# Filler matmuls on the tensor engine around the router, the first gather and the last scatter of each layer

A Trainium2 kernel in raw Bass, reviewed for correctness before it was run.

## The reference

~~~python
import math
import jax
import jax.numpy as jnp
from jax import lax
import numpy as np
D_MODEL = 2048
BATCH = 1
SEQ = 256
DEPTH = 2
MIX_WIDTH = D_MODEL
SWA_WIDTH = MIX_WIDTH // 2
DN_WIDTH = MIX_WIDTH - SWA_WIDTH
HEAD_DIM = 64
N_Q_HEADS = SWA_WIDTH // HEAD_DIM
KV_GROUP = 8
N_KV_HEADS = N_Q_HEADS // KV_GROUP
WINDOW = 128
BLOCK = 128
ROPE_THETA = 10000.0
DN_HEAD_DIM = 128
DN_HEADS = DN_WIDTH // DN_HEAD_DIM
CONV_WIDTH = 4
CHUNK = 64
N_EXPERTS = 16
N_GROUPS = 4
EXPERTS_PER_GROUP = N_EXPERTS // N_GROUPS
TOP_K = 2
D_EXPERT = D_MODEL // 4
ALPHA = (2 * DEPTH) ** 0.25
BETA_INIT = (8 * DEPTH) ** -0.25
LN_EPS = 1e-5
RMS_EPS = 1e-6
SWA_KV_DIM = N_KV_HEADS * HEAD_DIM
DN_QKV_DIM = 3 * DN_WIDTH
PROJ_SIZES = (SWA_WIDTH, SWA_KV_DIM, SWA_KV_DIM, DN_QKV_DIM, DN_WIDTH, DN_HEADS, DN_HEADS)
PROJ_DIM = sum(PROJ_SIZES)
kernel_name = "hymba_swa_sink_gdn_grouped_moe_deepnorm"
def layer_norm(x, g, b):
    xf = x.astype(jnp.float32)
    mu = jnp.mean(xf, axis=-1, keepdims=True)
    xc = xf - mu
    var = jnp.mean(xc * xc, axis=-1, keepdims=True)
    return (xc * lax.rsqrt(var + LN_EPS) * g.astype(jnp.float32) + b.astype(jnp.float32)).astype(x.dtype)
def rope_tables(positions):
    inv_freq = 1.0 / (ROPE_THETA ** (jnp.arange(0, HEAD_DIM, 2, dtype=jnp.float32) / HEAD_DIM))
    ang = positions.astype(jnp.float32)[..., None] * inv_freq
    return jnp.cos(ang), jnp.sin(ang)
def apply_rope(x, cos, sin):
    xf = x.astype(jnp.float32)
    x1, x2 = jnp.split(xf, 2, axis=-1)
    c = cos[:, :, None, :]
    s = sin[:, :, None, :]
    return jnp.concatenate([x1 * c - x2 * s, x2 * c + x1 * s], axis=-1).astype(x.dtype)
def sliding_window_attention(q, k, v, sinks):
    B, S = q.shape[0], q.shape[1]
    nb = S // BLOCK
    qb = q.reshape(B, nb, BLOCK, N_KV_HEADS, KV_GROUP, HEAD_DIM)
    pad = ((0, 0), (BLOCK, 0), (0, 0), (0, 0))
    kp = jnp.pad(k, pad).reshape(B, nb + 1, BLOCK, N_KV_HEADS, HEAD_DIM)
    vp = jnp.pad(v, pad).reshape(B, nb + 1, BLOCK, N_KV_HEADS, HEAD_DIM)
    kb = jnp.concatenate([kp[:, :-1], kp[:, 1:]], axis=2)
    vb = jnp.concatenate([vp[:, :-1], vp[:, 1:]], axis=2)
    s = jnp.einsum('bnqhgd,bnkhd->bnhgqk', qb, kb).astype(jnp.float32) * (HEAD_DIM ** -0.5)
    qpos = jnp.arange(BLOCK)[:, None] + BLOCK
    kpos = jnp.arange(2 * BLOCK)[None, :]
    rel = qpos - kpos
    band = (rel >= 0) & (rel < WINDOW)
    not_pad = (jnp.arange(nb)[:, None, None] > 0) | (kpos >= BLOCK)[None]
    valid = band[None] & not_pad
    s = jnp.where(valid[None, :, None, None], s, -jnp.inf)
    sink = jnp.broadcast_to(
        sinks.astype(jnp.float32).reshape(N_KV_HEADS, KV_GROUP)[None, None, :, :, None, None],
        s.shape[:-1] + (1,))
    p = jax.nn.softmax(jnp.concatenate([s, sink], axis=-1), axis=-1)[..., :-1]
    o = jnp.einsum('bnhgqk,bnkhd->bnqhgd', p.astype(v.dtype), vb)
    return o.reshape(B, S, N_Q_HEADS * HEAD_DIM)
def causal_depthwise_conv(x, w):
    C = x.shape[-1]
    return lax.conv_general_dilated(
        x, w[:, None, :].astype(x.dtype), window_strides=(1,),
        padding=[(CONV_WIDTH - 1, 0)], dimension_numbers=('NWC', 'WIO', 'NWC'),
        feature_group_count=C)
def l2norm(x):
    return x * lax.rsqrt(jnp.sum(x * x, axis=-1, keepdims=True) + RMS_EPS)
def gated_delta_rule(q, k, v, g, beta):
    B, S, H, DK = q.shape
    DV = v.shape[-1]
    n = S // CHUNK
    def chunk(t):
        return t.reshape(B, n, CHUNK, H, -1).transpose(0, 3, 1, 2, 4)
    q, k, v = chunk(q), chunk(k), chunk(v)
    g = g.reshape(B, n, CHUNK, H).transpose(0, 3, 1, 2)
    beta = beta.reshape(B, n, CHUNK, H).transpose(0, 3, 1, 2)
    gc = jnp.cumsum(g, axis=-1)
    idx = jnp.arange(CHUNK)
    causal = idx[:, None] >= idx[None, :]
    strict = idx[:, None] > idx[None, :]
    decay = jnp.exp(jnp.where(causal, gc[..., :, None] - gc[..., None, :], -jnp.inf))
    kb = k * beta[..., None]
    vb = v * beta[..., None]
    L = jnp.where(strict, jnp.einsum('bhncd,bhnsd->bhncs', kb, k) * decay, 0.0)
    eye = jnp.eye(CHUNK, dtype=L.dtype)
    T = lax.linalg.triangular_solve(eye + L, jnp.broadcast_to(eye, L.shape),
                                    left_side=True, lower=True, unit_diagonal=True)
    u = jnp.einsum('bhncs,bhnsv->bhncv', T, vb)
    w = jnp.einsum('bhncs,bhnsk->bhnck', T, kb * jnp.exp(gc)[..., None])
    a_qk = jnp.where(causal, jnp.einsum('bhncd,bhnsd->bhncs', q, k) * decay, 0.0)
    qg = q * jnp.exp(gc)[..., None]
    kd = k * jnp.exp(gc[..., -1:] - gc)[..., None]
    glast = jnp.exp(gc[..., -1])
    xs = tuple(jnp.moveaxis(t, 2, 0) for t in (u, w, a_qk, qg, kd, glast))
    def step(state, inp):
        u_i, w_i, a_i, qg_i, kd_i, gl_i = inp
        v_new = u_i - jnp.einsum('bhck,bhkv->bhcv', w_i, state)
        o_i = jnp.einsum('bhck,bhkv->bhcv', qg_i, state) + jnp.einsum('bhcs,bhsv->bhcv', a_i, v_new)
        state = state * gl_i[..., None, None] + jnp.einsum('bhck,bhcv->bhkv', kd_i, v_new)
        return state, o_i
    s0 = jnp.zeros((B, H, DK, DV), jnp.float32)
    _, o = lax.scan(step, s0, xs)
    return o.transpose(1, 0, 3, 2, 4).reshape(B, S, H, DV)
def hybrid_mixer(h, w_in, sinks, conv_w, a_log, dt_bias, dn_norm_w, w_out, cos, sin):
    B, S, _ = h.shape
    proj = h @ w_in
    cuts = []
    off = 0
    for size in PROJ_SIZES[:-1]:
        off += size
        cuts.append(off)
    sq, sk, sv, dn_qkv, dn_z, dn_a, dn_b = jnp.split(proj, cuts, axis=-1)
    sq = apply_rope(sq.reshape(B, S, N_Q_HEADS, HEAD_DIM), cos, sin)
    sk = apply_rope(sk.reshape(B, S, N_KV_HEADS, HEAD_DIM), cos, sin)
    sv = sv.reshape(B, S, N_KV_HEADS, HEAD_DIM)
    attn_out = sliding_window_attention(sq, sk, sv, sinks)
    dn_qkv = jax.nn.silu(causal_depthwise_conv(dn_qkv, conv_w)).astype(jnp.float32)
    dq, dk, dv = jnp.split(dn_qkv, 3, axis=-1)
    dq = l2norm(dq.reshape(B, S, DN_HEADS, DN_HEAD_DIM)) * (DN_HEAD_DIM ** -0.5)
    dk = l2norm(dk.reshape(B, S, DN_HEADS, DN_HEAD_DIM))
    dv = dv.reshape(B, S, DN_HEADS, DN_HEAD_DIM)
    beta = jax.nn.sigmoid(dn_b.astype(jnp.float32))
    g = -jnp.exp(a_log.astype(jnp.float32)) * jax.nn.softplus(
        dn_a.astype(jnp.float32) + dt_bias.astype(jnp.float32))
    o = gated_delta_rule(dq, dk, dv, g, beta)
    z = dn_z.reshape(B, S, DN_HEADS, DN_HEAD_DIM).astype(jnp.float32)
    o = (o * lax.rsqrt(jnp.mean(o * o, axis=-1, keepdims=True) + RMS_EPS)
         * dn_norm_w.astype(jnp.float32) * jax.nn.silu(z))
    dn_out = o.reshape(B, S, DN_WIDTH).astype(h.dtype)
    return jnp.concatenate([attn_out, dn_out], axis=-1) @ w_out
def grouped_moe(h, router_w, router_bias, w_gate, w_up, w_down):
    B, S, D = h.shape
    t = h.reshape(-1, D)
    scores = jax.nn.sigmoid((t @ router_w).astype(jnp.float32))
    sel = scores + router_bias.astype(jnp.float32)
    grp_top = lax.top_k(sel.reshape(-1, N_GROUPS, EXPERTS_PER_GROUP), 2)[0]
    gidx = jnp.argmax(jnp.sum(grp_top, axis=-1), axis=-1)
    in_group = (jnp.arange(N_EXPERTS) // EXPERTS_PER_GROUP)[None, :] == gidx[:, None]
    _, eidx = lax.top_k(jnp.where(in_group, sel, -jnp.inf), TOP_K)
    wsel = jnp.take_along_axis(scores, eidx, axis=-1)
    wsel = wsel / jnp.sum(wsel, axis=-1, keepdims=True)
    gates = jnp.sum(jax.nn.one_hot(eidx, N_EXPERTS, dtype=jnp.float32) * wsel[..., None], axis=1)
    a = jnp.einsum('td,edf->etf', t, w_gate)
    u = jnp.einsum('td,edf->etf', t, w_up)
    hidden = jax.nn.silu(a) * u * gates.T.astype(t.dtype)[..., None]
    out = jnp.einsum('etf,efd->td', hidden, w_down)
    return out.reshape(B, S, D)
def setup_inputs(seed: int = 0) -> dict:
    key = jax.random.key(seed)
    ks = jax.random.split(key, 20)
    f32 = jnp.float32
    def nrm(k, shape, scale):
        return jax.random.normal(k, shape, f32) * scale
    x = nrm(ks[0], (BATCH, SEQ, D_MODEL), 1.0)
    positions = jnp.broadcast_to(jnp.arange(SEQ, dtype=jnp.int32), (BATCH, SEQ))
    w_in = nrm(ks[1], (DEPTH, D_MODEL, PROJ_DIM), D_MODEL ** -0.5)
    attn_sinks = nrm(ks[2], (DEPTH, N_Q_HEADS), 0.5)
    conv_w = nrm(ks[3], (DEPTH, CONV_WIDTH, DN_QKV_DIM), CONV_WIDTH ** -0.5)
    a_log = jnp.log(jax.random.uniform(ks[4], (DEPTH, DN_HEADS), f32, 1.0, 16.0))
    dt = jnp.exp(jax.random.uniform(ks[5], (DEPTH, DN_HEADS), f32, math.log(1e-3), math.log(1e-1)))
    dt_bias = dt + jnp.log(-jnp.expm1(-dt))
    dn_norm_w = 1.0 + nrm(ks[6], (DEPTH, DN_HEAD_DIM), 0.02)
    w_out = nrm(ks[7], (DEPTH, MIX_WIDTH, D_MODEL), MIX_WIDTH ** -0.5 * BETA_INIT)
    ln1_g = 1.0 + nrm(ks[8], (DEPTH, D_MODEL), 0.02)
    ln1_b = nrm(ks[9], (DEPTH, D_MODEL), 0.02)
    router_w = nrm(ks[10], (D_MODEL, N_EXPERTS), D_MODEL ** -0.5)
    router_bias = nrm(ks[11], (N_EXPERTS,), 0.01)
    w_gate = nrm(ks[12], (DEPTH, N_EXPERTS, D_MODEL, D_EXPERT), D_MODEL ** -0.5)
    w_up = nrm(ks[13], (DEPTH, N_EXPERTS, D_MODEL, D_EXPERT), D_MODEL ** -0.5)
    w_down = nrm(ks[14], (DEPTH, N_EXPERTS, D_EXPERT, D_MODEL), D_EXPERT ** -0.5 * BETA_INIT)
    ln2_g = 1.0 + nrm(ks[15], (DEPTH, D_MODEL), 0.02)
    ln2_b = nrm(ks[16], (DEPTH, D_MODEL), 0.02)
    return {"x": x, "positions": positions, "w_in": w_in, "attn_sinks": attn_sinks,
            "conv_w": conv_w, "a_log": a_log, "dt_bias": dt_bias, "dn_norm_w": dn_norm_w,
            "w_out": w_out, "ln1_g": ln1_g, "ln1_b": ln1_b, "router_w": router_w,
            "router_bias": router_bias, "w_gate": w_gate, "w_up": w_up, "w_down": w_down,
            "ln2_g": ln2_g, "ln2_b": ln2_b}
def reference(x, positions, w_in, attn_sinks, conv_w, a_log, dt_bias, dn_norm_w, w_out,
              ln1_g, ln1_b, router_w, router_bias, w_gate, w_up, w_down, ln2_g, ln2_b):
    cos, sin = rope_tables(positions)
    for l in range(DEPTH):
        mix = hybrid_mixer(x, w_in[l], attn_sinks[l], conv_w[l], a_log[l], dt_bias[l],
                           dn_norm_w[l], w_out[l], cos, sin)
        x = layer_norm(ALPHA * x + mix, ln1_g[l], ln1_b[l])
        ffn = grouped_moe(x, router_w, router_bias, w_gate[l], w_up[l], w_down[l])
        x = layer_norm(ALPHA * x + ffn, ln2_g[l], ln2_b[l])
    return x
_drawn_inputs = setup_inputs
def setup_inputs(seed=0):
    import zlib
    import numpy as np
    out = dict(_drawn_inputs(seed))
    spreads = {}
    factors = {'attn_sinks': 4.108, 'dn_norm_w': 3.969}
    for name, (base, spread) in spreads.items():
        noise = np.random.default_rng([zlib.crc32(name.encode()), seed]).standard_normal(out[name].shape)
        drawn = base * np.exp(spread * noise) if base else spread * noise
        out[name] = jnp.asarray(drawn.astype(out[name].dtype))
    for name, factor in factors.items():
        out[name] = (out[name] * factor).astype(out[name].dtype)
    return out
~~~

## The kernel before

This version passed the check below.

Parts that the change does not touch are left out, as marked.

~~~python
from contextlib import ExitStack
import numpy as np
import concourse.bass as bass
from concourse import mybir
F32 = mybir.dt.float32
F32R = mybir.dt.float32r
I32 = mybir.dt.int32
ACT = mybir.ActivationFunctionType
ALU = mybir.AluOpType
AX = mybir.AxisListType
P = 128
WINDOW = 128
HEAD_DIM = 64
ROPE_THETA = 10000.0
LN_EPS = 1e-5
RMS_EPS = 1e-6
N_GROUPS = 4
SLOTS = 64
RING = 6
SIN_LIMIT = 3.1415925
class Signal:
    def __init__(self, sem, per):
# ... lines 23 to 44 left out
def trunk(nc, x_in, positions, w_in, attn_sinks, conv_w, a_log, dt_bias, dn_norm_w, w_out, ln1_g, ln1_b,
          router_w, router_bias, w_gate, w_up, w_down, ln2_g, ln2_b, out):
    depth, D, proj_dim = w_in.shape
    T = x_in.shape[1]
    NT = T // P
    KC = D // P
# ... lines 51 to 58 left out
    F = w_gate.shape[3]
    FC = F // P
    EPG = n_exp // N_GROUPS
    EXTRA = 2 * T // SLOTS
    TURNS = n_exp + EXTRA
    assert n_exp % 2 == 0 and EXTRA % 2 == 0
    ALPHA = float((2 * depth) ** 0.25)
    HALF = n_dn // 2
    PANEL = 512
    PIECE = 4 * PANEL
# ... lines 69 to 74 left out
    IN_PANELS = [("q", 0), ("q", PANEL), ("kv", off_kv)]
    IN_PANELS += [("dn", off_dn + which * dn_dim + half * PANEL) for half in range(2) for which in range(3)]
    IN_PANELS += [("z", off_z), ("z", off_z + PANEL)]
    N_IN = len(IN_PANELS)
    N_OUT = D // PANEL
    MIX_PIECES = 4 * (N_IN + N_OUT)
    ORDER = [(i, j) for i in range(N_IN) for j in range(4)]
# ... lines 82 to 84 left out
    SCATTER_BANKS = [4, 5, 6, 7, 1, 3, 4, 1]
    GATHER_BANKS = [2, 3, 0, 1]
    DOWN_ORDER = [1, 2, 3, 0]
    XT_BANKS = [[0, 2, 5, 6, 1, 3, 4, 7], [2, 3, 6, 7, 0, 1, 2, 3]]
    EXP_SLOTS = 2 * RING
    PAIR_PIECES = 24
    PAIR_COUNTED = PAIR_PIECES - 2
    assert MIX_PIECES % RING == 0 and PAIR_PIECES == 2 * EXP_SLOTS
    MIX_USES = MIX_PIECES // RING
    LEVELS = P.bit_length() - 1
    N_FLAGS = 3 * n_exp
    AB_AT, TAPS_AT, COLS_AT = T, T + 64, T + 64 + 12 * n_dn
    assert COLS_AT + 2 * depth * KC <= PANEL
    ctx = ExitStack()
    with ctx:
        def sb(name, shape, dt=F32):
            return ctx.enter_context(nc.sbuf_tensor(name, shape, dt))
        def signal(name, per):
            return Signal(ctx.enter_context(nc.semaphore(name)), per)
# ... lines 104 to 117 left out
        BLK = P // 2
# ... lines 119 to 166 left out
        def state(h):
            return prob_t[:, 2 + h // 2, (h % 2) * P:(h % 2 + 1) * P]
        ident = sb("ident", [P, P])
        tri = sb("tri", [P, P])
        tri_strict = sb("tri_strict", [P, P])
# ... lines 172 to 176 left out
        pair_full = region_a[:, LEVELS * P:(LEVELS + 1) * P]
        win_mask = sb("win_mask", [P, 3 * P])
        slot_id = sb("slot_id", [P, P])
        before = sb("before", [P, EPG, EPG])
# ... lines 181 to 215 left out
        mean_var = sb("mean_var", [P, NT, 2])
        ln2_cols = sb("ln2_cols", [P, 2, depth, KC])
        ln2_rows = region_b[0:2 * depth * KC, 0:P]
        ln_s = sb("ln_s", [P, 3, NT])
        r = sb("r", [P, 10, NT, n_exp])
# ... lines 221 to 232 left out
        pairs_f = sb("pairs_f", [P, 1])
        pairs = sb("pairs", [P, depth + 1], I32)
        last_pairs = sb("last_pairs", [P, depth], I32)
        pair_n = sb("pair_n", [P, 1], I32)
        extra_n = sb("extra_n", [P, depth], I32)
        extra_e = sb("extra_e", [P, EXTRA], I32)
        bank = [ctx.enter_context(nc.psum_tensor(f"bank{i}", [P, PANEL], F32)) for i in range(8)]
# ... lines 240 to 365 left out
        def _(pool):
            s = Steps(pool, pool_steps, 0)
            def select(ap, op, fill, base, pattern):
                s.link(pool.affine_select(out=ap, in_=ap, compare_op=op, fill=fill, base=base,
                                          pattern=pattern, channel_multiplier=1))
            s.do(pool.memset(ident[:, :], 0.0))
            s.do(pool.memset(pairs[:, :], 0))
            s.do(pool.memset(w_rout[:, :, :], 0.0))
# ... lines 374 to 376 left out
            s.sync()
            select(ident[:, :], ALU.not_equal, 1.0, 0, [[-1, P]])
            pool.sem_inc(consts.sem, 1)
            s.do(pool.memset(ones[:, :], 1.0))
            s.do(pool.memset(tri[:, :], 0.0))
            s.do(pool.memset(tri_strict[:, :], 0.0))
            s.do(pool.memset(level_full[:, :, :], 0.0))
            s.do(pool.memset(win_mask[:, :], -1e30))
            s.do(pool.memset(pair_full[:, :], 0.0))
            s.do(pool.memset(sum_groups[:, :], 0.0))
# ... lines 387 to 403 left out
            for j in (0, 2):
                own = win_mask[:, j * P:(j + 1) * P]
                s.link(pool.affine_select(out=own, in_=own, compare_op=ALU.is_gt, fill=0.0, base=0,
                                          pattern=[[1, P]], channel_multiplier=-1))
            select(win_mask[:, P:2 * P], ALU.is_ge, 0.0, 0, [[-1, P]])
            for lev in range(LEVELS - 1):
                b = 1 << lev
# ... lines 411 to 420 left out
            for rows in blocks:
                s.do(pool.tensor_copy(level_mask[rows, :, :], level_full[rows, 0:LEVELS - 1, rows]))
                s.do(pool.tensor_copy(pair_mask[rows, :], pair_full[rows, rows]))
                s.do(pool.tensor_copy(ident_c[rows, :], ident[rows, rows]))
            s.sync()
            s.link(pool.affine_select(out=before[:, :, :], in_=before[:, :, :], compare_op=ALU.is_ge, fill=1.0,
# ... lines 427 to 436 left out
        def _(sp):
# ... lines 438 to 441 left out
            for w, a in enumerate((ln2_g, ln2_b)):
                sp.dma_start(ln2_rows[w * depth * KC:(w + 1) * depth * KC, :], a.rearrange("l (k p) -> (l k) p", p=P))\
                    .then_inc(cols_loaded.sem, 16)
            sp.wait_ge(consts.sem, 1)
            def load(n, counted, src):
                sp.wait_ge(ring_free.sem, counted + (n + 1 + RING if n >= RING else n + 1 + PAIR_PIECES - PAIR_COUNTED))
                dst = piece(n)
                if src.shape[-1] != PANEL:
                    dst = dst[:, :, 0:src.shape[-1]]
                sp.dma_start(dst, src).then_inc(landed[n % RING].sem, 16)
            def expert_pair(counted, turn, experts, l=None):
                for n in range(PAIR_PIECES):
# ... lines 454 to 468 left out
                    if n < 16:
                        w = (w_gate_v, w_up_v)[n // 8]
                        src = w[bass.ds(le, 1), :, n % 8 // 2, :].rearrange("a p f -> (a p) f")
                    else:
                        src = w_down_v[bass.ds(le, 1), :, (n - 16) // 2, :].rearrange("a p d -> (a p) d")
                    sp.dma_start(exp_slot[n % EXP_SLOTS], src).then_inc(landed[n % EXP_SLOTS].sem, 16)
            for l in range(depth):
                pairs0 = sp.value_load(pairs[0:1, bass.ds(l, 1)], min_val=l * n_exp // 2,
                                       max_val=depth * TURNS // 2) if l else 0
                first = sp.snap(l * (MIX_PIECES - 1) + pairs0 * PAIR_COUNTED) if l else 0
                def row(a):
                    return a[bass.ds(l, 1)].rearrange("a n -> (a n)").partition_broadcast(P)
                for n, (i, j) in enumerate(ORDER):
                    if i < N_IN:
                        kind, c0 = IN_PANELS[i]
                        width = 2 * kv_dim if kind == "kv" else PANEL
                        load(n, first, w_in_v[bass.ds(l, 1), :, 4 * j:4 * j + 4, c0:c0 + width]
                             .rearrange("a p k n -> (a p) k n"))
                    else:
                        c0 = (i - N_IN) * PANEL
                        load(n, first, w_out_v[bass.ds(l, 1), :, 4 * j:4 * j + 4, c0:c0 + PANEL]
# ... lines 490 to 503 left out
                    if (i, j) == (N_IN + 2, 0):
                        sp.wait_ge(to_done.sem, to_done.at(l, 4))
                        sp.dma_start(ln_par[:, 0, :], row(ln1_g)).then_inc(ln1_loaded.sem, 16)
                        sp.dma_start(ln_par[:, 1, :], row(ln1_b)).then_inc(ln1_loaded.sem, 16)
                first_e = first + (MIX_PIECES - 1)
                expert_pair(first_e, pairs0, (l * n_exp, l * n_exp + 1), l)
                with sp.Fori(1, n_exp // 2) as e:
                    expert_pair(first_e + e * PAIR_COUNTED, pairs0 + e, (l * n_exp + e * 2, l * n_exp + e * 2 + 1))
                sp.wait_ge(route_ready.sem, l + 1)
                sp.sem_inc(route_seen.sem, 1)
                more = sp.value_load(extra_n[0:1, bass.ds(l, 1)], min_val=0, max_val=EXTRA // 2)
                with sp.If(more > 0):
                    with sp.Fori(0, more) as j:
                        e0 = sp.value_load(extra_e[0:1, bass.ds(j * 2, 1)], min_val=0, max_val=n_exp - 1)
                        e1 = sp.value_load(extra_e[0:1, bass.ds(j * 2 + 1, 1)], min_val=0, max_val=n_exp - 1)
                        expert_pair(first_e + (n_exp // 2 + j) * PAIR_COUNTED, pairs0 + (n_exp // 2 + j),
                                    (l * n_exp + e0, l * n_exp + e1))
                sp.wait_ge(ln_done.sem, ln_done.at(l, 4))
                sp.dma_start(ln_par[:, 0, :], row(ln2_g)).then_inc(affine_loaded.sem, 16)
                sp.dma_start(ln_par[:, 1, :], row(ln2_b)).then_inc(affine_loaded.sem, 16)
            for t in range(NT):
                for side in range(2):
                    cols = slice(side * D // 2, (side + 1) * D // 2)
                    sp.wait_ge(final_ready.sem, 2 * t + side + 1)
                    sp.dma_start(out[0, t * P:(t + 1) * P, cols], x_nat[:, t, cols]).then_inc(stored.sem, 16)
            sp.wait_ge(stored.sem, 16 * 2 * NT)
        @block.tensor
        def _(pe):
            pe.wait_ge(consts.sem, 1)
            def transposes(g, src, dst):
                for j in range(4):
                    last = pe.transpose(dst[:, j * P:(j + 1) * P], src(j), ident[:, :])
                return last
            def turn_x(g, rnd, dst):
                t, c = g // 4, 4 * (g % 4)
                transposes(g, lambda j: x_nat[:, t, (c + j) * P:(c + j + 1) * P], dst).then_inc(xt_done.sem, 1)
            for l in range(depth):
                pairs0 = pairs1 if l else 0
                uses = pe.snap(l * MIX_USES + pairs0 * 2) if l else 0
                def arrived(n, before_):
                    pe.wait_ge(landed[n % RING].sem, (before_ + (n // RING + 1)) * 16)
                def turn_tile(t):
                    for g in range(4 * t, 4 * t + 4):
                        pe.wait_ge(layer_open.sem, layer_open.at(l, g // 2 + 1))
                        turn_x(g, 0, bank[XT_BANKS[0][g]])
                turn_tile(0)
                owed = [0]
                def k_step(i, k, tiles=(0, 1)):
                    kind = IN_PANELS[i][0] if i < N_IN else "out"
                    j, kk = k // 4, k % 4
                    n = ORDER.index((i, j))
                    if k == 0 and tiles[0] == 0:
                        if 2 <= i <= 10:
                            pe.wait_ge(proj_read.sem, proj_read.at(l, i - 1))
                        if i in (11, 12):
                            pe.wait_ge(z_read.sem, z_read.at(l, i - 10))
                        if i > 12:
                            pe.wait_ge(proj_read.sem, proj_read.at(l, i - 3))
                    if i in (11, 12) and k in (8, 12) and tiles[0] == 0:
                        pe.wait_ge(to_read.sem, to_read.at(l, k // 2 - 2))
                    if kk == 0 and tiles[0] == 0:
                        arrived(n, uses)
                    b = [bank[2 * (i % 2)], bank[2 * (i % 2) + 1]]
                    width = 2 * kv_dim if kind == "kv" else PANEL
                    w = piece(n)
                    def settle(m):
                        if kk == 0 and owed[0]:
                            m.then_inc(ring_free.sem, owed[0])
                            owed[0] = 0
                    if kind == "dn":
                        for c in range(4):
# ... lines 575 to 580 left out
                            if k == KC - 1 and c == 1:
                                m.then_inc(proj_done.sem, 1)
                    else:
                        lhs = mixT if kind == "out" else xT
                        for t in tiles:
                            m = pe.matmul(b[t][:, 0:width], lhs[:, k, t * P:(t + 1) * P],
# ... lines 587 to 634 left out
                for g in range(4):
                    t, c = g // 2, 4 * (g % 2)
                    pe.wait_ge(roped.sem, roped.at(l, 2))
                    if g == 1:
# ... lines 639 to 643 left out
                        if l == 0:
                            pe.wait_ge(cols_loaded.sem, 32)
                            pe.transpose(bank[4][:, COLS_AT:COLS_AT + 2 * depth * KC], ln2_rows,
                                         ident[0:2 * depth * KC, 0:2 * depth * KC])
                        pe.transpose(bank[4][:, TAPS_AT:TAPS_AT + taps_nat.shape[0]], taps_nat[:, :],
                                     ident[0:taps_nat.shape[0], 0:taps_nat.shape[0]]).then_inc(ab_done.sem, 1)
                    if g == 3:
                        pe.wait_ge(tq_read.sem, tq_read.at(l, 1))
# ... lines 652 to 687 left out
                for i in range(n_q // 2 + 1):
                    for h in (2 * i, 2 * i + 1) if 2 * i < n_q else ():
                        if h >= 2:
                            pe.wait_ge(pt_read.sem, pt_read.at(l, h - 1))
                        for j in range(3):
                            m = pe.transpose(bank[4 + h % 2][:, j * P:(j + 1) * P],
                                             probs[:, h, j * P:(j + 1) * P], ident[:, :])
                        m.then_inc(pt_done.sem, 1)
                    if i:
# ... lines 697 to 708 left out
                        for o, pt in pair:
                            pe.matmul(o[:, P:T], v_nat[:, 1, vs], pt[:, 2 * P:3 * P], start=False, stop=True)\
                                .then_inc(pv_done.sem, 1)
                    for _ in range(2 if i < 3 else 1):
                        k_step(6, owing.pop(0))
                assert not owing
# ... lines 715 to 726 left out
                pe.wait_ge(rows_ready.sem, rows_ready.at(l, 1))
                pe.transpose(bank[7][:, 0:P], gate_rows[:, :, :].rearrange("p r i -> p (r i)"), ident[:, :])\
                    .then_inc(rows_turned.sem, 1)
                panel(9, 0, 6)
# ... lines 731 to 745 left out
                for half in range(2):
# ... lines 747 to 750 left out
                    for t in range(NT):
# ... lines 752 to 761 left out
                        for kind in range(2):
                            for hh in range(2):
                                at = ((kind * NT + t) * 2 + half) * 2 + hh
                                for row_of in range(2):
                                    lo = 64 * row_of
                                    m = pe.matmul(bank[4 + row_of][:, kind * T + hh * P:kind * T + (hh + 1) * P],
                                                  ident[lo:lo + 16, lo + at:lo + at + 1].to_broadcast([16, P]),
                                                  gate_rows_t[lo:lo + 16, :], start=True, stop=True)
                        m.then_inc(spread_done.sem, 1)
# ... lines 771 to 776 left out
                        m.then_inc(pair_done.sem, 1)
                        meanwhile(4 if half == 0 else 2)
                        pe.wait_ge(pair_read.sem, pair_read.at(l, n + 1))
                        transposes(0, lambda j: k_h[:, j, tok], bank[6])
# ... lines 781 to 795 left out
                    for lev in range(LEVELS - 1):
# ... lines 797 to 799 left out
                        in_quarters(lambda t, h: bank[4 + 2 * t][:, off(h)],
                                    lambda t, h, rows: l_t[rows, t, h, rows],
                                    lambda t, h, rows: inv_c[rows, t, h, :] if lev else ident[rows, rows])\
                            .then_inc(lt_done.sem, 1)
                        meanwhile(2 - half)
# ... lines 805 to 839 left out
                    pe.wait_ge(v0_ready.sem, v0_ready.at(l, half + 1))
                    for h in range(HALF):
                        pe.matmul(bank[6][:, h * P:(h + 1) * P], k_out[:, h], v_new[:, 0, h], start=True, stop=True)
                    for h in range(HALF):
                        m = pe.matmul(bank[5][:, h * P:(h + 1) * P], a_t[:, 0, h], v_new[:, 0, h], start=True, stop=True)
                    m.then_inc(s_done.sem, 1)
                    meanwhile(2)
                    pe.wait_ge(s_ready.sem, s_ready.at(l, half + 1))
                    for h in range(HALF):
                        pe.matmul(bank[4][:, h * P:(h + 1) * P], inv_t[:, 1, h], v_beta[:, 1, h], start=True, stop=False)
                        m = pe.matmul(bank[4][:, h * P:(h + 1) * P], w_t(h), state(h), start=False, stop=True)
                    m.then_inc(v1_done.sem, 1)
                    for h in range(HALF):
                        pe.matmul(bank[6][:, h * P:(h + 1) * P], q_h[:, h, P:T], state(h), start=True, stop=True)
                    meanwhile(2)
                    pe.wait_ge(v1_ready.sem, v1_ready.at(l, half + 1))
                    for h in range(HALF):
                        m = pe.matmul(bank[7][:, h * P:(h + 1) * P], a_t[:, 1, h], v_new[:, 1, h], start=True, stop=True)
                    m.then_inc(o1_done.sem, 1)
                    meanwhile(len(left))
                    if half == 1:
                        pe.wait_ge(o_ready.sem, o_ready.at(l, 2))
                    turn_out(half)
                panel(11, 12)
                panel(12, 12)
                panel(13)
                last_panel()
                for t in range(NT):
                    for g in range(4 * t, 4 * t + 4):
                        pe.wait_ge(ln_done.sem, ln_done.at(l, g // 2 + 1))
                        if g >= 6:
                            pe.wait_ge(xt_act.sem, xt_act.at(l, 4 + g - 5))
                        turn_x(g, 1, bank[XT_BANKS[1][g]])
                    pe.wait_ge(xt_act.sem, xt_act.at(l, 8 + 2 * t))
                    if l == t == 0:
                        pe.wait_ge(rout_loaded.sem, 32)
                    if t:
                        pe.wait_ge(xt_dve.sem, xt_dve.at(l, 6))
                    if t:
                        pe.wait_ge(part_read.sem, part_read.at(l, 1))
                    for k in range(KC):
                        a = k % 4
                        m = pe.matmul(bank[4][32 * a:32 * a + 32, t * P:(t + 1) * P], w_rout[:, k, :],
                                      xT[:, k, t * P:(t + 1) * P], start=(k < 4), stop=(k >= KC - 4))
                    m.then_inc(part_done.sem, 1)
                for t in range(NT):
                    pe.wait_ge(part_read.sem, part_read.at(l, t + 1))
                    m = pe.matmul(bank[5][:, 64 + t * n_exp:64 + (t + 1) * n_exp], logit_part[:, t, :],
                                  sum_groups[:, :], start=True, stop=True)
                m.then_inc(logit_done.sem, 1)
                pe.wait_ge(member_ready.sem, member_ready.at(l, 1))
                member = r[:, 4]
                pe.matmul(bank[5][:, 0:n_exp], tri_strict[:, :], member[:, 0, :], start=True, stop=True)
                pe.matmul(bank[5][:, n_exp:2 * n_exp], tri_strict[:, :], member[:, 1, :], start=True, stop=False)
                pe.matmul(bank[5][:, n_exp:2 * n_exp], ones[:, :], member[:, 0, :], start=False, stop=True)
                pe.matmul(bank[5][:, 2 * n_exp:3 * n_exp], ones[:, :], member[:, 0, :], start=True, stop=False)
                pe.matmul(bank[5][:, 2 * n_exp:3 * n_exp], ones[:, :], member[:, 1, :], start=False, stop=True)\
                    .then_inc(rank_done.sem, 1)
                def gather():
                    for b in range(4):
                        for j in range(4):
                            for t in range(NT):
                                c = 4 * b + j
                                m = pe.matmul(bank[GATHER_BANKS[b]][:, j * P:(j + 1) * P],
                                              x_nat[:, t, c * P:(c + 1) * P], pick2[:, t, :],
                                              start=(t == 0), stop=(t == NT - 1))
                        m.then_inc(gather_done.sem, 1)
                def scatter(i, pieces=range(8)):
                    for n in pieces:
                        t, c = n // 4, n % 4
                        if n >= 6:
                            pe.wait_ge(scat_added.sem, scat_added.at(i + l, 1 if n == 6 else 5))
                        pe.matmul(bank[SCATTER_BANKS[n]][:, :], scat[:, t, :], y_hi[:, c * PANEL:(c + 1) * PANEL],
                                  start=True, stop=False)
                        pe.matmul(bank[SCATTER_BANKS[n]][:, :], scat[:, t, :], y_lo[:, c * PANEL:(c + 1) * PANEL],
                                  start=False, stop=True).then_inc(scat_put.sem, 1)
                pe.wait_ge(pick2_ready.sem, pairs0 + (l + 1))
                gather()
                pe.wait_ge(moe_open.sem, l + 1)
                pairs1 = pe.value_load(pairs[0:1, bass.ds(l + 1, 1)], min_val=n_exp // 2, max_val=depth * TURNS // 2)
                def pair_turn(q, last):
                    uses_e = pe.snap((l + 1) * MIX_USES + q * 2)
                    uses_o = pe.snap(q * 2)
                    def here(n):
                        slot, again = n % EXP_SLOTS, n // EXP_SLOTS
                        pe.wait_ge(landed[slot].sem, ((uses_e if slot < RING else uses_o) + (again + 1)) * 16)
                    for w in range(2):
                        for j in range(4):
                            n = 8 * w + 2 * j
                            here(n)
                            here(n + 1)
                            if w == 0:
                                pe.wait_ge(gather_read.sem, gather_read.at(q, j + 1))
                            for kk in range(4):
                                k = 4 * j + kk
                                for e in range(2):
                                    rows = slice(e * SLOTS, (e + 1) * SLOTS)
                                    m = pe.matmul(bank[2 + w][rows, :],
                                                  xg_half[k // 8][:, k % 8 * P + rows.start:k % 8 * P + rows.stop],
                                                  exp_slot[(n + e) % EXP_SLOTS][:, kk * PANEL:(kk + 1) * PANEL],
                                                  start=(k == 0), stop=(k == KC - 1))
                                    if k == 0 and w == 1 and e == 0:
                                        m.then_inc(ring_free.sem, 2)
                            m.then_inc(*((ring_free.sem, 2) if j < 3 else (gateup_done.sem, 1)))
                    pe.wait_ge(scat_ready.sem, q + (l + 1))
                    for t in range(NT):
                        m = pe.transpose(bank[0][:, t * P:(t + 1) * P], pick2[:, t, :], ident[:, :])
                        if t == 0:
                            m.then_inc(ring_free.sem, 2)
                    for t in range(NT):
                        pe.matmul(bank[0][:, NT * P:NT * P + 2], pick2[:, t, :], gate_col[:, t, :],
                                  start=(t == 0), stop=(t == NT - 1))
                    pe.wait_ge(y_ready.sem, (q + (l + 1)) * 4)
                    scatter(q, range(5))
                    pe.wait_ge(hid_ready.sem, q + 1)
                    scatter(q, [5])
                    for f in range(FC):
                        m = pe.transpose(bank[2][:, f * P:(f + 1) * P], hid_n[:, f * P:(f + 1) * P], ident[:, :])
                    m.then_inc(hidt_done.sem, 1)
                    scatter(q, [6, 7])
                    pe.wait_ge(hidt_read.sem, q + 1)
                    for f in range(FC):
                        n = 16 + 2 * f
                        here(n)
                        here(n + 1)
                        for c in DOWN_ORDER:
                            if f == 0:
                                pe.wait_ge(scat_added.sem, scat_added.at(q + l, c + 1 if c else 7))
                            for e in range(2):
                                rows = slice(e * SLOTS, (e + 1) * SLOTS)
                                m = pe.matmul(bank[4 + c][rows, :], hid_t[:, f, rows],
                                              exp_slot[(n + e) % EXP_SLOTS][:, c * PANEL:(c + 1) * PANEL],
                                              start=(f == 0), stop=(f == FC - 1))
                            if f == FC - 1:
                                m.then_inc(down_done.sem, 1)
                        if f < FC - 1:
                            m.then_inc(ring_free.sem, 2)
                    pe.wait_ge(scat_ready.sem, q + (l + 2))
                    pe.wait_ge(scat_added.sem, scat_added.at(q + l, 8))
                    if not last:
                        pe.wait_ge(pick2_ready.sem, q + (l + 2))
                        gather()
                last_pair = pe.value_load(last_pairs[0:1, bass.ds(l, 1)], min_val=n_exp // 2 - 1,
                                          max_val=depth * TURNS // 2)
                with pe.Fori(pairs0, last_pair) as q:
                    pair_turn(pe.snap(q * 1), False)
                pair_turn(last_pair, True)
                pe.wait_ge(scat_ready.sem, pairs1 + (l + 1))
                pe.wait_ge(y_ready.sem, (pairs1 + (l + 1)) * 4)
                scatter(pairs1)
        @block.scalar
        def _(act):
            act.wait_ge(consts.sem, 1)
            def take_x(layer, t):
                for g in (4 * t, 4 * t + 1):
                    act.wait_ge(xt_done.sem, xt_done.at(layer, g + 1))
                    src = bank[XT_BANKS[0][g]]
                    if layer == 0:
                        m = act.activation(xT[:, g % 4 * 4:g % 4 * 4 + 4, t * P:(t + 1) * P],
                                           src[:, :].rearrange("p (c t) -> p c t", c=4), ACT.Copy)
                    else:
                        for j in range(4):
                            c = g % 4 * 4 + j
                            m = act.activation(xT[:, c, t * P:(t + 1) * P], src[:, j * P:(j + 1) * P], ACT.Identity,
                                               scale=ln2_cols[:, 0, layer - 1, c:c + 1],
                                               bias=ln2_cols[:, 1, layer - 1, c:c + 1])
                    m.then_inc(xt_act.sem, 1)
            for t in range(NT):
                act.wait_ge(x_loaded[t].sem, 16)
                act.sem_inc(layer_open.sem, 2)
            for t in range(NT):
                take_x(0, t)
            for l in range(depth):
                s = Steps(act, act_steps, l)
                def read_x(g, rnd, src):
                    t, c = g // 4, 4 * (g % 4)
                    act.wait_ge(xt_done.sem, xt_done.at(l, 8 * rnd + g + 1))
                    act.activation(xT[:, c:c + 4, t * P:(t + 1) * P],
                                   src[:, :].rearrange("p (c t) -> p c t", c=4), ACT.Copy).then_inc(xt_act.sem, 1)
                if l == 0:
                    act.wait_ge(rope_dve.sem, 1)
                    act.activation(sin_t[:, :, :], ang[:, 1], ACT.Sin).then_inc(rope_act.sem, 1)
                    act.activation(cos_t[:, :, :], ang[:, 2], ACT.Sin).then_inc(rope_act.sem, 1)
# ... lines 1023 to 1046 left out
                def norms(half):
                    act.wait_ge(silu_done.sem, silu_done.at(l, 6 * half + 6))
                    for u in range(6):
# ... lines 1050 to 1057 left out
                        if u >= 2:
# ... lines 1059 to 1063 left out
                            act.activation(rot_ab[n % 2], bank[4 + n % 2][:, :], ACT.Sqrt,
                                           bias=eps_dn[:, w:w + 1], scale=float(dk) if w == 0 else 1.0)\
                                .then_inc(norm_sqrt.sem, 1)
                rot_ab = [rot_a[:, :], rot_b[:, :]]
# ... lines 1068 to 1157 left out
                m.then_inc(acc_ready.sem, 1)
                pairs0 = pairs1 if l else 0
                def gather_out(n):
                    for b in range(4):
# ... lines 1162 to 1165 left out
                act.wait_ge(moe_open.sem, l + 1)
                pairs1 = act.value_load(pairs[0:1, bass.ds(l + 1, 1)], min_val=n_exp // 2, max_val=depth * TURNS // 2)
                def pair_turn(q, last):
                    act.wait_ge(gateup_done.sem, q * 2 + 1)
# ... lines 1170 to 1185 left out
                last_pair = act.value_load(last_pairs[0:1, bass.ds(l, 1)], min_val=n_exp // 2 - 1,
                                           max_val=depth * TURNS // 2)
                with act.Fori(pairs0, last_pair) as q:
                    pair_turn(act.snap(q * 1), False)
                pair_turn(last_pair, True)
                for t in range(NT):
# ... lines 1192 to 1195 left out
                    for side in range(2):
                        cols = slice(side * D // 2, (side + 1) * D // 2)
                        act.activation(x_nat[:, t, cols], acc[:, t, cols], ACT.Identity, scale=ln_s[:, 1, t:t + 1],
                                       bias=ln_s[:, 2, t:t + 1]).then_inc(layer_open.sem, 1)
                    if l + 1 < depth:
                        take_x(l + 1, t)
                s.close()
        @block.vector
        def _(dve):
# ... lines 1205 to 1207 left out
            def take_x(layer, g):
# ... lines 1209 to 1211 left out
                if layer == 0:
                    m = dve.tensor_copy(xT[:, c0:c0 + 4, t * P:(t + 1) * P], src[:, :].rearrange("p (c t) -> p c t", c=4))
                else:
                    for j in range(4):
                        c = c0 + j
# ... lines 1217 to 1220 left out
            for g in (2, 3, 6, 7):
                take_x(0, g)
            for l in range(depth):
                s = Steps(dve, dve_steps, l)
                def read_x(g, rnd, src):
# ... lines 1226 to 1229 left out
                if l == 0:
# ... lines 1231 to 1248 left out
                    dve.wait_ge(rope_act.sem, 2)
                else:
                    affine = Steps(dve, affine_steps, l - 1)
                    dve.wait_ge(affine_loaded.sem, affine_loaded.at(l - 1, 32))
# ... lines 1253 to 1301 left out
                if l == 0:
                    dve.tensor_copy(ln2_cols[:, :, :, :].rearrange("p w l k -> p (w l k)"),
                                    bank[4][:, COLS_AT:COLS_AT + 2 * depth * KC]).then_inc(cols_read.sem, 1)
                s.sync()
                stt(out=gates[:, 0], in0=gates[:, 4], scalar=-1.0, in1=gates[:, 4], op0=ALU.mult, op1=ALU.max)\
# ... lines 1307 to 1327 left out
                def conv(p):
                    half, w = p // 3, p % 3
                    i = 3 + p
                    for b in range(2):
# ... lines 1332 to 1337 left out
                        for tap in range(4):
                            back = 3 - tap
                            for c in range(2):
# ... lines 1341 to 1343 left out
                                if tap == 0:
                                    w_c = taps[:, 3 * 3 * n_dn + chunk + c:3 * 3 * n_dn + chunk + c + 1]
                                    s.do(ts(o, src, w_c, None, ALU.mult))
                                else:
                                    back = tap
                                    w_c = taps[:, (3 - tap) * 3 * n_dn + chunk + c:(3 - tap) * 3 * n_dn + chunk + c + 1]
# ... lines 1350 to 1364 left out
                for h in range(n_q):
                    dve.wait_ge(score_done.sem, score_done.at(l, h + 1))
                    stt(out=probs[:, h, :], in0=bank[4 + h % 4][:, 0:3 * P], scalar=HEAD_DIM ** -0.5,
                        in1=win_mask[:, :], op0=ALU.mult, op1=ALU.add).then_inc(score_read.sem, 1)
                dve.wait_ge(score_read.sem, score_read.at(l, n_q))
                s.do(dve.tensor_reduce(mx[:, 0, :], probs[:, :, 0:P], AX.X, ALU.max))
# ... lines 1371 to 1660 left out
                for t in range(NT):
# ... lines 1662 to 1664 left out
                    add_scattered(pairs1, range(4 * t + 1, 4 * t + 4))
                    dve.wait_ge(scat_added.sem, scat_added.at(pairs1 + l, 4 * t + 4))
                    for c in range(4):
                        statistics(t, c, acc)
# ... lines 1669 to 1675 left out
                s.close()
            dve.wait_ge(affine_loaded.sem, affine_loaded.at(depth - 1, 32))
            for t in range(NT):
                dve.wait_ge(layer_open.sem, layer_open.at(depth, 2 * t + 2))
                tt(x_nat[:, t, :], x_nat[:, t, :], ln_par[:, 0, :], ALU.mult).then_inc(final_steps.sem, 1)
                dve.wait_ge(final_steps.sem, t + 1)
# ... lines 1682 to 1684 left out
_INS = ["x", "positions", "w_in", "attn_sinks", "conv_w", "a_log", "dt_bias", "dn_norm_w", "w_out", "ln1_g",
        "ln1_b", "router_w", "router_bias", "w_gate", "w_up", "w_down", "ln2_g", "ln2_b"]
def kernel(**inputs):
# ... lines 1688 to 1693 left out
    for name in _INS:
        a = _np.ascontiguousarray(inputs[name])
        arrays[f"in_{name}_dram"] = a
        args.append(nc.dram_tensor(f"in_{name}_dram", a.shape, _mybir.dt.from_np(a.dtype), kind="ExternalInput").ap())
    shape = tuple(inputs["x"].shape)
    args.append(nc.dram_tensor("out_0_dram", shape, _mybir.dt.float32, kind="ExternalOutput").ap())
# ... lines 1700 to 1703 left out
~~~

## The change

The tensor engine idles while other engines normalise, route and add, and after such gaps its clock is gated down. The change adds a helper, `spin(b, n)`, that issues `n` throwaway matmuls of `ident` by `win_mask` into a PSUM bank not otherwise in use. Calls are placed just before the long waits in the router phase, before the first gather, after the last expert pair and between the final scatter pieces. The results are never read, so real matmuls should meet a warm array with no change to the numbers.

~~~diff
--- before.py
+++ after.py
@@ -533,8 +533,11 @@
             def transposes(g, src, dst):
                 for j in range(4):
                     last = pe.transpose(dst[:, j * P:(j + 1) * P], src(j), ident[:, :])
                 return last
+            def spin(b, n):
+                for _ in range(n):
+                    pe.matmul(bank[b][:, 0:3 * P], ident[:, :], win_mask[:, :], start=True, stop=True)
             def turn_x(g, rnd, dst):
                 t, c = g // 4, 4 * (g % 4)
                 transposes(g, lambda j: x_nat[:, t, (c + j) * P:(c + j + 1) * P], dst).then_inc(xt_done.sem, 1)
             for l in range(depth):
@@ -869,8 +872,9 @@
                         pe.wait_ge(ln_done.sem, ln_done.at(l, g // 2 + 1))
                         if g >= 6:
                             pe.wait_ge(xt_act.sem, xt_act.at(l, 4 + g - 5))
                         turn_x(g, 1, bank[XT_BANKS[1][g]])
+                    spin(4 if t else 5, 2 if t else 6)
                     pe.wait_ge(xt_act.sem, xt_act.at(l, 8 + 2 * t))
                     if l == t == 0:
                         pe.wait_ge(rout_loaded.sem, 32)
                     if t:
@@ -881,13 +885,16 @@
                         a = k % 4
                         m = pe.matmul(bank[4][32 * a:32 * a + 32, t * P:(t + 1) * P], w_rout[:, k, :],
                                       xT[:, k, t * P:(t + 1) * P], start=(k < 4), stop=(k >= KC - 4))
                     m.then_inc(part_done.sem, 1)
+                    if t == 0:
+                        spin(5, 3)
                 for t in range(NT):
                     pe.wait_ge(part_read.sem, part_read.at(l, t + 1))
                     m = pe.matmul(bank[5][:, 64 + t * n_exp:64 + (t + 1) * n_exp], logit_part[:, t, :],
                                   sum_groups[:, :], start=True, stop=True)
                 m.then_inc(logit_done.sem, 1)
+                spin(6, 13)
                 pe.wait_ge(member_ready.sem, member_ready.at(l, 1))
                 member = r[:, 4]
                 pe.matmul(bank[5][:, 0:n_exp], tri_strict[:, :], member[:, 0, :], start=True, stop=True)
                 pe.matmul(bank[5][:, n_exp:2 * n_exp], tri_strict[:, :], member[:, 1, :], start=True, stop=False)
@@ -912,8 +919,9 @@
                         pe.matmul(bank[SCATTER_BANKS[n]][:, :], scat[:, t, :], y_hi[:, c * PANEL:(c + 1) * PANEL],
                                   start=True, stop=False)
                         pe.matmul(bank[SCATTER_BANKS[n]][:, :], scat[:, t, :], y_lo[:, c * PANEL:(c + 1) * PANEL],
                                   start=False, stop=True).then_inc(scat_put.sem, 1)
+                spin(6, 4)
                 pe.wait_ge(pick2_ready.sem, pairs0 + (l + 1))
                 gather()
                 pe.wait_ge(moe_open.sem, l + 1)
                 pairs1 = pe.value_load(pairs[0:1, bass.ds(l + 1, 1)], min_val=n_exp // 2, max_val=depth * TURNS // 2)
@@ -983,11 +991,15 @@
                                           max_val=depth * TURNS // 2)
                 with pe.Fori(pairs0, last_pair) as q:
                     pair_turn(pe.snap(q * 1), False)
                 pair_turn(last_pair, True)
+                spin(2, 4)
                 pe.wait_ge(scat_ready.sem, pairs1 + (l + 1))
                 pe.wait_ge(y_ready.sem, (pairs1 + (l + 1)) * 4)
-                scatter(pairs1)
+                scatter(pairs1, range(6))
+                if l < depth - 1:
+                    spin(2, 10)
+                scatter(pairs1, [6, 7])
         @block.scalar
         def _(act):
             act.wait_ge(consts.sem, 1)
             def take_x(layer, t):
~~~

## The check

The check is the build for the chip, then a run in the instruction-level simulator with its race detector on. The run must end, and the outputs must be finite and agree with the reference within bounds. The ways it can end:

A. it passes
B. a data race: two accesses to the same memory (SBUF, PSUM or DRAM) that nothing orders, a PSUM bank conflict among them
C. a semaphore race: a wait that different increments can meet, or an increment or clear that is not ordered with a wait and can change what the wait sees
D. deadlock or hang: instructions wait on each other for ever, whether the build finds the cycle, the simulator stops, or the run times out
E. NaN or inf turns up in an output or on the way
F. wrong values: finite, but they differ from the reference by more than the check allows
G. a read of memory that was never written or still holds another tile's data, or an access out of bounds
H. the build refuses the kernel: no space, an operand or instruction that the hardware rules do not allow, or a check of the builder such as low-precision accumulation
I. the chip stops the program with an error

## The review, before the run

`spin` adds no wait and no increment, so all semaphore counts stay as they were. What matters is whether each target bank is free at its new write: 384 columns, all 128 partitions, `start=True`.

**Operands.** `ident` and `win_mask` are F32 `[P, P]` and `[P, 3 * P]`, so the output is 384 columns, below the 512 of a bank. `win_mask` is fully memset to -1e30 and then edited, so the products stay finite. The first wait on `consts` covers only `ident`. By the first spin, however, the DVE has used `win_mask` for the scores and the tensor engine has waited on work that follows. Safe.

**`spin(5, 6)` and `spin(5, 3)` at t = 0.** Bank 5's last visible use is the `a_t` product in the delta rule. Its readers feed `mixT`, the out panels and `ln_done`, which `turn_x` has already waited for. The next users are the logit matmuls, on the same engine. Safe as far as the visible code shows.

**`spin(6, 13)` and `spin(6, 4)`.** Bank 6 last held round-1 group 2, since `XT_BANKS[1][2]` is 6. ACT reads it, and `xt_act.at(l, 8)` was waited for at t = 0. Logits and ranks are in bank 5 and the gather uses 2, 3, 0, 1. Safe.

**`spin(2, 4)` and `spin(2, 10)`.** Bank 2 last held the transposed `hid_n`. `pe.wait_ge(hidt_read.sem, q + 1)` precedes the down matmuls, and the last pair does not gather. `SCATTER_BANKS` has no 2. Splitting the scatter into `range(6)` and `[6, 7]` keeps order, waits and the eight `scat_put` increments. Safe.

**`spin(4, 2)` at t = 1.** This place deserves the least trust. The t = 0 trip writes the router partial sums into `bank[4][32 * a:32 * a + 32, 0:P]` and signals `part_done`. Another engine then copies them to `logit_part` and signals `part_read`. The t = 1 trip runs in this order:

1. `turn_x` for groups 4 to 7, after `ln_done.at(l, 3)` and `(l, 4)`, and `xt_act.at(l, 5)` and `(l, 6)`.
2. `spin(4, 2)`, which overwrites `bank[4][:, 0:3 * P]`.
3. Waits on `xt_act.at(l, 10)` and `xt_dve.at(l, 6)`, then `part_read.at(l, 1)`.
4. The t = 1 router matmuls into columns `P:2 * P`.

Columns 0 to 127 of the spin are exactly the t = 0 partial sums, on all four quadrants. The wait that protects them comes after the spin.

The waits ahead of the spin do not visibly help. `xt_act` 5 and 6 concern the t = 0 copies, already covered by the wait for 8 before the partial sums were made. `ln_done` 3 and 4 say that tile 1 is normalised, which needs no router result. They would order the copy only if the engine behind `ln_done` held tile 1 back until tile 0's partial sums had been read. That code is left out, but such an order would stall tile 1's normalisation. The explicit `part_read` wait on the t = 1 matmuls suggests that nothing earlier supplies the order.

Disjoint columns would not rescue it either. The Trainium skill's PSUM page says a tensor-engine write and another engine's read in the same bank and quadrant collide whatever the columns. If the spin ran first, tile 0's logits would become mask values and its routing would be wrong, but an unordered write and read should be reported before outputs are compared. Bank 5 would have been free at this point.

**Deadlock and build.** There is no new wait, no open accumulation group is cut by a spin's `start=True`, and the operand types and sizes are legal.

Chances: A 17%, B 72%, C 1%, D 1%, E 1%, F 5%, G 1%, H 1%, I 1%.

Forecast: B

## The result

The version failed with a data race.

~~~text
PsumBankConflict: PSUM bank conflict (core 0): PE WRITE(bank4) and the earlier Activation READ(bank4) both use PSUM bank 4, partitions 0-31, and nothing orders them: the earlier instruction is Activation instruction #128 and engine PE is only synchronized with Activation instructions through #127. Two engines may not access one 2048-byte PSUM bank within the same 32-partition quadrant at the same time, reads included and whether or not their bytes overlap (here partitions 0-127 on Activation and 0-127 on PE): the bank is one single-ported RAM per partition and the hardware does not arbitrate. On trn2 the NEFF runs to completion and NRT reports TRAINIUM_NC_ERROR_TYPE_PSUM_COLLISION (NRT_EXEC_COMPLETED_WITH_ERR, code 1004), a colliding read can return corrupted data and a colliding Activation or DVE write is mostly dropped; measured for every pairing of a PE write, an Activation read or write and a DVE read or write in one block, clean across quadrants and across banks. Order the two with a semaphore wait, or put them on different banks. (neuron-cc's scheduler fences such pairs, in a pass concourse does not run; Tile serializes the accesses to each PSUM bank.)
Prior Instruction I-6832 : ACT Activation wait:S[part_done]>=1 out=[dt.float32@prob_t_set:[[1536, 128], [1, 128]]] in=[dt.float32@bank4_set:[[512, 128], [1, 128]], 0, 1, 0] func=ActivationFunctionType.Copy  update:S[part_read]++1
Current Instruction I-3433 :  PE Matmult out=[dt.float32@bank4_set:[[512, 128], [1, 384]]] in=[dt.float32@win_mask_set:[[384, 128], [1, 384]], dt.float32@ident_set:[[128, 128], [1, 128]]] start_tensor_calc=True stop_tensor_calc=True tile_size=(128, 128) tile_position=(0, 0) 
~~~

## The repair

A later version passed the same check. Against the failing version:

~~~diff
--- before.py
+++ after.py
@@ -867,19 +867,19 @@
                 panel(12, 12)
                 panel(13)
                 last_panel()
                 for t in range(NT):
                     for g in range(4 * t, 4 * t + 4):
                         pe.wait_ge(ln_done.sem, ln_done.at(l, g // 2 + 1))
                         if g >= 6:
                             pe.wait_ge(xt_act.sem, xt_act.at(l, 4 + g - 5))
                         turn_x(g, 1, bank[XT_BANKS[1][g]])
-                    spin(4 if t else 5, 2 if t else 6)
+                    spin(5, 2 if t else 6)
                     pe.wait_ge(xt_act.sem, xt_act.at(l, 8 + 2 * t))
                     if l == t == 0:
                         pe.wait_ge(rout_loaded.sem, 32)
                     if t:
                         pe.wait_ge(xt_dve.sem, xt_dve.at(l, 6))
                     if t:
                         pe.wait_ge(part_read.sem, part_read.at(l, 1))
                     for k in range(KC):
                         a = k % 4
~~~

## Why

**The fault.** The line is `spin(4 if t else 5, 2 if t else 6)`. At t = 1 it issues two matmuls into `bank[4][:, 0:3 * P]` while an Activation read of that bank may still be pending.

**Who owns bank 4 there.** At t = 0 the router matmuls put their partial sums into `bank[4][32 * a:32 * a + 32, t * P:(t + 1) * P]`, which is columns 0 to 127 over all four quadrants. The last of them raises `part_done`. The prior instruction in the message waits on `S[part_done]>=1`, reads 128 partitions by 128 columns of `bank4_set`, and ends with `S[part_read]++1`. Since `part_done` rises once per t, the value 1 is the t = 0 trip of layer 0. That read takes the tile 0 sums.

**The order on the tensor engine.** After the t = 0 router matmuls the engine runs:

1. `spin(5, 3)`;
2. the t = 1 transposes for groups 4 to 7, with waits on `ln_done.at(l, 3)` and `(l, 4)` and on `xt_act.at(l, 5)` and `(l, 6)`;
3. `spin(4, 2)`;
4. the waits on `xt_act.at(l, 10)`, `xt_dve.at(l, 6)` and `part_read.at(l, 1)`.

Of the waits in step 4, the last names the read, and all three stand after the spin. The `xt_act` values 5 and 6 lie below the 8 already awaited at t = 0, so they add no order. The code behind `ln_done` is left out, but the message settles that point: "engine PE is only synchronized with Activation instructions through #127", and the read is #128. The current instruction, with `win_mask_set` and `ident_set` as inputs and 384 columns of bank 4 as output, is the spin.

The message calls the read the earlier one, so in this run the read came first. The error is that nothing requires it. Disjoint columns would not have helped, because the check works by bank and 32-partition quadrant. Here the columns overlap as well.

**The repair.** One expression changes: `spin(5, 2 if t else 6)`. The t = 1 filler now writes bank 5. Between the spins of t = 0 and the logit matmuls, which this same engine issues into bank 5 after the loop, no printed line has another engine use that bank. The t = 1 transposes go to banks 0, 1, 2 and 3 by `XT_BANKS[1]`. Bank 4 is next written by the t = 1 router matmuls, which already stand behind `part_read.at(l, 1)`.

This is a cure and not a silencing. The unordered write is gone, no dependency is hidden, and the tile 0 sums can no longer be overwritten before they are read. The diff shows no other line, and that version passed. The other spins and the split of the last scatter therefore have nothing to do with the failure.

Another cure would move the bank 4 spin below the `part_read` wait (not run). It would put the filler after the waits it is meant to fill.

**Not settled.** No run shows the spin landing before the read, and none shows whether the filler matmuls bring any speed.

## On a chip

Yes, if the two accesses overlap in time; no chip run is shown. By the Trainium skill's PSUM page, a tensor-engine write that meets another engine's read in one bank and quadrant raises `PSUM_COLLISION`, ends the run with status 1004 and can corrupt the read. By the code, a spin that finished before the read would replace tile 0's router partial sums with mask values, and its routing would be computed from those; that outcome was not run.

## The review in hindsight

The forecast was right and named the line. The deciding step was to list the t = 1 trip in issue order and note that "The wait that protects them comes after the spin."

It then tested whether an earlier wait could supply the same order. It found `xt_act` 5 and 6 already covered by the wait for 8, and it read the explicit `part_read` wait as a sign that nothing before it did the job. The open point for that spin was `ln_done`, whose code is left out, and the review marked it as unproved. The tool's "only synchronized with Activation instructions through #127" closes it the way the review leaned.

It also saw that bank 5 was free there, which is the repair. The spins it called safe stayed unchanged in the version that passed.

## What to carry to other kernels

A matmul whose result is never read is still a PSUM write, so it needs the same checks as a real one. Look for every earlier access to that bank by another engine and a wait on it above the new line, for later accesses by other engines that must wait for the new matmul, and for live data or an open accumulation group in the bank. When work is inserted just before a group of waits, check which of those waits were protecting the bank it touches, because the insertion runs ahead of them. In a helper whose bank depends on the loop trip, check each trip's bank separately; here bank 5 was free on both trips, and nothing ensured that bank 4 was free on the second.
